# A change to a kernel

A Trainium2 kernel in Tile for eight cores. Each change is traced through the code before it is run; then its result is given, and at the end why.

## The inputs

From the reference program:

~~~python
D_MODEL = 2048
BATCH = 1
SEQ = 256
DEPTH = 1
GRID_W = 64
CTX_LEN = 256
LRU_WIDTH = D_MODEL // 2
LRU_HEADS = 8
LRU_HEAD_DIM = LRU_WIDTH // LRU_HEADS
LRU_C = 8.0
CONV_W = 4
CONV_LEFT = 2
SGU_WIDTH = D_MODEL // 2
SGU_GROUPS = 8
SGU_GROUP_DIM = SGU_WIDTH // SGU_GROUPS
CHUNK = 128
ROWS_PER_CHUNK = CHUNK // GRID_W
MIX_WIDTH = LRU_WIDTH + SGU_WIDTH
IN_WIDTH = 2 * LRU_WIDTH + 2 * SGU_WIDTH
PEER_HEADS = 8
PEER_NKEYS = 128
PEER_EXPERTS = PEER_NKEYS * PEER_NKEYS
PEER_QDIM = 256
PEER_HALF = PEER_QDIM // 2
PEER_TOPK = 16
PEER_BLOCK = 128
N_MOD = 6
EPS = 1e-6
kernel_name = "hybrid_rglru_sgu_peer_prefix_dit"
_drawn_inputs = setup_float32
def setup_float32(seed: int = 0) -> dict:
    key = jax.random.key(0)
    ks = jax.random.split(key, 32)
    f32 = jnp.float32
    D = D_MODEL
    def nrm(k, shape, scale):
        return jax.random.normal(k, shape, f32) * scale
    u_a = jax.random.uniform(ks[14], (DEPTH, 2, LRU_WIDTH), f32, 0.9, 0.999)
    s_a = u_a ** (1.0 / LRU_C)
    lru_lambda = jnp.log(s_a) - jnp.log1p(-s_a)
    return {
        "x": nrm(ks[0], (BATCH, SEQ, D), 1.0),
        "c": nrm(ks[1], (BATCH, D), 1.0),
        "ctx": nrm(ks[2], (BATCH, CTX_LEN, D), 1.0),
        "c_ctx": nrm(ks[3], (D,), 1.0),
        "w_mod": nrm(ks[4], (DEPTH, D, N_MOD * D), D ** -0.5),
        "b_mod": nrm(ks[5], (DEPTH, N_MOD * D), 0.02),
        "norm1_g": 1.0 + nrm(ks[6], (DEPTH, D), 0.02),
        "norm2_g": 1.0 + nrm(ks[7], (DEPTH, D), 0.02),
        "w_in": nrm(ks[8], (DEPTH, D, IN_WIDTH), D ** -0.5),
        "conv_w": nrm(ks[9], (DEPTH, CONV_W, LRU_WIDTH), CONV_W ** -0.5),
        "conv_b": nrm(ks[10], (DEPTH, LRU_WIDTH), 0.02),
        "lru_wa": nrm(ks[11], (DEPTH, 2, LRU_HEADS, LRU_HEAD_DIM, LRU_HEAD_DIM), LRU_HEAD_DIM ** -0.5),
        "lru_ba": nrm(ks[12], (DEPTH, 2, LRU_WIDTH), 0.02),
        "lru_wx": nrm(ks[13], (DEPTH, 2, LRU_HEADS, LRU_HEAD_DIM, LRU_HEAD_DIM), LRU_HEAD_DIM ** -0.5),
        "lru_bx": nrm(ks[15], (DEPTH, 2, LRU_WIDTH), 0.02),
        "lru_lambda": lru_lambda,
        "sgu_w": nrm(ks[16], (DEPTH, SGU_GROUPS, CHUNK, CHUNK), CHUNK ** -0.5),
        "sgu_b": nrm(ks[17], (DEPTH, SGU_GROUPS, CHUNK), 0.02),
        "w_out": nrm(ks[18], (DEPTH, MIX_WIDTH, D), MIX_WIDTH ** -0.5),
        "peer_wq": nrm(ks[19], (DEPTH, D, PEER_HEADS * PEER_QDIM), D ** -0.5),
        "peer_k1": nrm(ks[20], (DEPTH, PEER_HEADS, PEER_NKEYS, PEER_HALF), PEER_HALF ** -0.5),
        "peer_k2": nrm(ks[21], (DEPTH, PEER_HEADS, PEER_NKEYS, PEER_HALF), PEER_HALF ** -0.5),
        "peer_u": nrm(ks[22], (DEPTH, PEER_EXPERTS, D), D ** -0.5),
        "peer_v": nrm(ks[23], (DEPTH, PEER_EXPERTS, D), PEER_HEADS ** -0.5),
        "final_g": 1.0 + nrm(ks[24], (D,), 0.02),
    }
def setup_float32(seed=0):
    import zlib
    import numpy as np
    out = dict(_drawn_inputs(seed))
    spreads = {}
    factors = {'norm1_g': 2.949,
     'norm2_g': 6.639,
     'lru_ba': 8.0,
     'lru_bx': 8.0,
     'sgu_b': 8.0,
     'final_g': 2.917}
    for name, (base, spread) in spreads.items():
        noise = np.random.default_rng([zlib.crc32(name.encode()), seed]).standard_normal(out[name].shape)
        drawn = base * np.exp(spread * noise) if base else spread * noise
        out[name] = __import__('jax').numpy.asarray(drawn.astype(out[name].dtype))
    for name, factor in factors.items():
        out[name] = (out[name] * factor).astype(out[name].dtype)
    return out
def setup_inputs():
    return {k: jnp.asarray(v).astype(jnp.bfloat16) for k, v in setup_float32(0).items()}
~~~

## The kernel

This version passes the check below.

~~~python
import math
from concourse import bass, mybir
from concourse.masks import make_identity
AX = ("core_a", "core_b", "hbm")
BF = mybir.dt.bfloat16
F32 = mybir.dt.float32
U32 = mybir.dt.uint32
A = mybir.AluOpType
AF = mybir.ActivationFunctionType
GROUPS = [list(range(8))]
K = 1024
LN_EXP = "natural_log_exp_and_others"
GELU = "gelu_apprx_tanh_and_others"
EXP_TANH = "exp_and_others"
ET = mybir.EngineType
def input_shard_spec():
    return {
        "x": (None, None, AX),
        "ctx": (None, None, AX),
        "w_in": (None, AX, None),
        "norm1_g": (None, AX),
        "norm2_g": (None, AX),
        "final_g": (AX,),
        "conv_w": (None, None, AX),
        "conv_b": (None, AX),
        "lru_wa": (None, None, AX, None, None),
        "lru_ba": (None, None, AX),
        "lru_wx": (None, None, AX, None, None),
        "lru_bx": (None, None, AX),
        "lru_lambda": (None, None, AX),
        "sgu_w": (None, AX, None, None),
        "sgu_b": (None, AX, None),
        "w_out": (None, None, AX),
        "peer_wq": (None, None, AX),
        "peer_k1": (None, AX, None, None),
        "peer_k2": (None, AX, None, None),
        "peer_u": (None, AX, None),
        "peer_v": (None, AX, None),
    }
def kernel(tc, ins, outs):
    nc = tc.nc
    with (
        tc.sbuf_pool(name="big", bufs=1) as big,
        tc.sbuf_pool(name="small", bufs=1) as sm,
        tc.psum_pool(name="ps", bufs=1) as ps,
        tc.manual_schedule(engines={ET.PE, ET.Activation, ET.DVE, ET.SP}),
    ):
        body(tc, nc, ins, outs, big, sm, ps)
def body(tc, nc, ins, outs, big, sm, ps):
    V, S, T, G = nc.vector, nc.scalar, nc.tensor, nc.gpsimd
    act = S.activation
    sync = mybir.DependencyInfo(mybir.DependencyClass.Sync, mybir.DependencyReason.DATA)
    use_table = S.preload_act_table_set
    bulk = []
    limit = [1572864]
    def load(out, in_, size=262144):
        i = nc.sync.dma_start(out=out, in_=in_)
        total, n = size, len(bulk)
        while n and total <= limit[0]:
            n -= 1
            total += bulk[n][1]
        if total > limit[0]:
            tc.add_manual_dep(i.ins, bulk[n][0].ins.name, sync, reason="bounded queue")
        bulk.append((i, size))
        return i
    def small(out, in_):
        nc.sync.dma_start(out=out, in_=in_)
    nstream = [0]
    def gather(dst, src, pattern, form="repeat", **kw):
        nstream[0] += 1
        with tc.collective(replica_groups=GROUPS, shared_outs=[dst], sems=1, stream=f"s{nstream[0]}") as cc:
            (recv,) = cc.sems
            inc = cc.remote_dma_broadcast_einops(dst, src, remote_sem=recv, **{form: pattern}, **kw)
            cc.wait_inc(recv, inc, acquire=[dst])
    A2A = "R p S f -> S p R f"
    AG = "R p f -> S p R f"
    ZG = "R (i b) f -> S (R i) b f"
    def at(name, shape, dt, off):
        return big.tile(shape, dt, name=name, offset=int(off * K))
    def mm(name, shape=(128, 512), dt=F32):
        return ps.tile(list(shape), dt, name=name, tag="mm", bufs=4)
    def psm(name, shape, dt=F32):
        return ps.tile(list(shape), dt, name=name, tag="sm", bufs=2)
    def ptr(name, shape, dt=BF):
        return ps.tile(list(shape), dt, name=name, tag="tr", bufs=2)
    flip = [0]
    last = [None]
    def evac(dst, src, eng=None):
        flip[0] ^= 1
        if eng is None:
            eng = "AV"[flip[0]]
        last[0] = {"V": V.tensor_copy, "A": S.copy, "P": G.tensor_copy}[eng](dst, src)
        return last[0]
    def hold(i, after):
        tc.add_manual_dep(i.ins, after.ins.name, sync, reason="after the exchange")
    cc_t = sm.tile([128, 2, 16], BF, name="cc_t")
    S.dma_start(out=cc_t[:, 0, :], in_=ins["c"][0].rearrange("(p k) -> p k", k=16))
    S.dma_start(out=cc_t[:, 1, :], in_=ins["c_ctx"].rearrange("(p k) -> p k", k=16))
    xin = at("xin", [128, 2, 2, 256], BF, 40)
    nc.sync.dma_start(out=xin[:, 0], in_=ins["ctx"][0].rearrange("(a p) d -> p a d", p=128))
    S.dma_start(out=xin[:, 1], in_=ins["x"][0].rearrange("(a p) d -> p a d", p=128))
    ng = sm.tile([128, 3, 2], BF, name="ng")
    vr2 = sm.tile([11, 128], BF, name="vr2")
    two = lambda a: a.rearrange("(p h) -> p h", h=2)
    S.dma_start(out=ng[:, 0, :], in_=two(ins["norm1_g"][0]))
    wi = at("wi", [128, 2, 4096], BF, 80)
    wsrc = ins["w_in"][0].rearrange("(p h) n -> p h n", p=128)
    def load_wi(s, hs=(0, 1)):
        for h in hs:
            load(wi[:, h, 1024 * s:1024 * s + 1024], wsrc[:, h, 1024 * s:1024 * s + 1024])
    pid = nc.sync.partition_id()
    wmod = ins["w_mod"][0].rearrange("(p k) n -> p k n", k=16)
    def load_wm(j, off, n=4, after=None):
        t = at(f"wm{j}", [128, 16, 256], BF, off)
        m = 16 // n
        for h in range(n):
            i = load(t[:, m * h:m * h + m, :], wmod[:, m * h:m * h + m, bass.ds(pid * 256 + j * 2048, 256)], 1048576 // n)
            if after is not None and h == 0:
                hold(i, after)
        return t
    bm = sm.tile([1, 6, 256], BF, name="bm")
    wm = {0: load_wm(0, 64, 2)}
    small(bm[:], ins["b_mod"].rearrange("o (j n) -> o j n", j=6)[:, :, bass.ds(pid * 256, 256)])
    wm[1] = load_wm(1, 72)
    limit[0] = 1048576
    load_wi(0)
    load_wi(3)
    wg = at("wg", [128, 4, 128], BF, 48)
    small(wg[:, 0:2, :], ins["lru_wa"][0, :, 0].rearrange("d i j -> i d j"))
    small(wg[:, 2:4, :], ins["lru_wx"][0, :, 0].rearrange("d i j -> i d j"))
    load_wi(1)
    load_wi(2)
    idn = sm.tile([128, 128], BF, name="idn")
    make_identity(nc, idn[:])
    idf = sm.tile([128, 128], F32, name="idf")
    make_identity(nc, idf[:])
    eps = sm.tile([128, 2], F32, name="eps")
    V.memset(eps[:, 0:1], 1e-6)
    V.memset(eps[:, 1:2], -math.log(2.0))
    mhalf = sm.tile([128, 2], F32, name="mhalf")
    V.memset(mhalf[:], -0.5)
    ones256 = at("ones256", [128, 256], BF, 63)
    V.memset(ones256[:], 1.0)
    onef = sm.tile([128, 1], F32, name="onef")
    V.memset(onef[:], 1.0)
    ones = sm.tile([128, 128], BF, name="ones")
    V.memset(ones[:], 1.0)
    brow = sm.tile([1, 4], BF, name="brow")
    V.memset(brow[:], 0.0)
    V.memset(brow[:, 0:1], 1.0)
    V.memset(brow[:, 2:3], 1.0)
    io128 = sm.tile([128, 128], BF, name="io128")
    G.iota(io128[:], [[1, 128]], base=0, channel_multiplier=0, allow_small_or_imprecise_dtypes=True)
    io16 = sm.tile([128, 16], BF, name="io16")
    G.iota(io16[:], [[1, 16]], base=0, channel_multiplier=0, allow_small_or_imprecise_dtypes=True)
    use_table(LN_EXP)
    cf = sm.tile([128, 32], F32, name="cf")
    V.tensor_scalar(cf[:], cc_t[:].rearrange("p a k -> p (a k)"), -80.0, None, A.max)
    ce = sm.tile([128, 32], F32, name="ce")
    act(ce[:], cf[:], AF.Exp, scale=-1.0)
    V.tensor_scalar(ce[:], ce[:], 1.0, None, A.add)
    V.reciprocal(ce[:], ce[:])
    V.tensor_tensor(cf[:], ce[:], cc_t[:].rearrange("p a k -> p (a k)"), A.mult)
    smat = sm.tile([128, 16, 2, 2], BF, name="smat")
    cfv = cf[:].rearrange("p (a k) -> p k a", a=2)
    V.tensor_copy(smat[:, :, :, 0], cfv)
    V.tensor_tensor(smat[:, :, :, 1], cfv, smat[:, :, :, 0], A.subtract)
    xsq = at("xsq", [128, 256], BF, 47)
    sx = sm.tile([128, 4], F32, name="sx")
    for i in range(4):
        act(xsq[:], xin[:, i // 2, i % 2], AF.Square, accum_out=sx[:, i:i + 1])
    sxg = sm.tile([128, 8, 4], F32, name="sxg")
    gather(sxg[:], sx[:], AG)
    r0 = 0
    for name, n in (("conv_w", 4), ("conv_b", 1), ("lru_ba", 2), ("lru_bx", 2), ("lru_lambda", 2)):
        src = ins[name][0]
        G.dma_start(out=vr2[r0:r0 + n, :], in_=src.unsqueeze(0) if name == "conv_b" else src)
        r0 += n
    tx = psm("tx", [128, 2, 256], BF)
    for a in range(2):
        for h in range(2):
            T.transpose(tx[:, h, 128 * a:128 * a + 128], xin[:, 1, a, h:256:2], idn[:])
    xT = at("xT", [128, 2, 256], BF, 46)
    V.tensor_copy(xT[:], tx[:])
    vt = sm.tile([128, 17], F32, name="vt")
    V.tensor_copy(vt[:, 0:2], ng[:, 0, :])
    md = sm.tile([128, 6, 2, 2], F32, name="md")
    pmod = {}
    def mod_mm(j, ks=range(16)):
        first, last_ = j != 4 and j != 3, j != 2 and j != 4
        if ks[0] == 0:
            if j < 2:
                pmod[j] = psm(f"pmod{j}", [128, 2, 4])[:]
            elif j == 2:
                pmod["all"] = ptr("pmod", (128, 3, 2, 4), F32)
            if j >= 2:
                pmod[j] = pmod["all"][:, j - 2]
            for h in range(2):
                T.matmul(pmod[j][:, h, :], bm[:, j, h:256:2], brow[:], start=h == 0 and first, stop=False)
        for k in ks:
            for h in range(2):
                T.matmul(pmod[j][:, h, :], wm[j][:, k, h:256:2],
                         smat[:, k].rearrange("p a b -> p (a b)"), start=False, stop=k == 15 and h == 1 and last_)
    def mod_red(j):
        V.tensor_reduce(md[:, j], pmod[j].rearrange("p h (s b) -> p h s b", b=2), mybir.AxisListType.X, A.add)
    def mod(j):
        mod_mm(j)
        mod_red(j)
    def warm_up(n, src=None, pool=mm):
        w = pool("warm", [128, 256])
        for _ in range(n):
            T.matmul(w[:], idn[:], ones256[:] if src is None else src, start=True, stop=True)
    mod_mm(0)
    mod_mm(1, range(8))
    warm_up(3)
    rx = sm.tile([128, 4], F32, name="rx")
    V.tensor_reduce(rx[:], sxg[:].rearrange("p r f -> p f r"), mybir.AxisListType.X, A.add)
    mod_red(0)
    act(rx[:], rx[:], AF.Ln, scale=1.0 / 2048, bias=eps[:, 0:1])
    act(rx[:], rx[:], AF.Exp, scale=-0.5)
    xn = at("xn", [128, 2, 2, 256], BF, 42)
    tpx = ptr("tpx", [128, 2, 512])
    for i in range(4):
        V.tensor_scalar(xn[:, i // 2, i % 2], xin[:, i // 2, i % 2], rx[:, i:i + 1], None, A.mult)
        for h in range(2):
            T.transpose(tpx[:, h, 128 * i:128 * i + 128], xn[:, i // 2, i % 2, h:256:2], idn[:])
    N1, CW, CB, BA, LAM, N2, FG = 0, 2, 6, 7, 11, 13, 15
    mod_mm(1, range(8, 16))
    mod_red(1)
    warm_up(3)
    pmm = sm.tile([128, 2, 2], F32, name="pmm")
    for h in range(2):
        V.tensor_scalar(pmm[:, h, :], md[:, 1, h, :], 1.0, vt[:, N1 + h:N1 + h + 1], A.add, A.mult)
    hn = at("hn", [128, 2, 512], BF, 44)
    for s in range(2):
        m = 1 - s
        act(hn[:, 0, 256 * s:256 * s + 256], tpx[:, 0, 256 * s:256 * s + 256], AF.Identity, scale=pmm[:, 0, m:m + 1],
            bias=md[:, 0, 0, m:m + 1])
        V.tensor_scalar(hn[:, 1, 256 * s:256 * s + 256], tpx[:, 1, 256 * s:256 * s + 256], pmm[:, 1, m:m + 1],
                        md[:, 0, 1, m:m + 1], A.mult, A.add)
    def proj(name, sec, s, off, eng=None):
        snd = at(f"{name}s", [128, 8, 256], BF, off)
        rcv = at(f"{name}r", [128, 8, 256], BF, off + 20)
        for q in range(4):
            p = mm(f"{name}p", (128, 2, 256))
            for i in range(2):
                c0 = 1024 * sec + 128 * (2 * q + i)
                for h in range(2):
                    T.matmul(p[:, i], wi[:, h, c0:c0 + 128], hn[:, h, 256 * s:256 * s + 256], start=h == 0, stop=h == 1)
            evac(snd[:, 2 * q:2 * q + 2, :], p[:], eng)
        gather(rcv[:], snd[:], A2A, form="rearrange")
        return rcv
    def reduce8(out, rcv):
        for r in range(8):
            T.matmul(out, idn[:], rcv[:, r, :], start=r == 0, stop=r == 7)
    vsn = at("vsn", [128, 8, 256], BF, 16)
    rv_ = at("rv", [128, 8, 256], BF, 36)
    def proj_v(n):
        for q in range(2):
            p = mm("vp", (128, 4, 128))
            for h in range(2):
                T.matmul(p[:].rearrange("p a b -> p (a b)"), hn[:, h, 256 + 128 * n:384 + 128 * n],
                         wi[:, h, 3072 + 512 * q:3584 + 512 * q], start=h == 0, stop=h == 1)
            evac(vsn[:, 4 * q:4 * q + 4, 128 * n:128 * n + 128], p[:], "VA"[n])
    rxc = proj("xc", 0, 0, 0)
    rxl = proj("xl", 0, 1, 4)
    small(ng[:, 1, :], two(ins["norm2_g"][0]))
    small(ng[:, 2, :], two(ins["final_g"]))
    wm[2] = load_wm(2, 152, after=last[0])
    kk = at("kk", [128, 3, 128], BF, 49)
    small(kk[:, 0, :], ins["peer_k1"][0, 0])
    small(kk[:, 1, :], ins["peer_k2"][0, 0])
    small(kk[:, 2, :], ins["sgu_w"][0, 0])
    bs = sm.tile([1, 128], BF, name="bs")
    small(bs[:], ins["sgu_b"][0])
    wm[4] = load_wm(4, 169)
    wm[3] = load_wm(3, 161)
    tv2 = psm("tv2", [128, 11], BF)
    T.transpose(tv2[:], vr2[:], idn[0:11, 0:11])
    V.tensor_copy(vt[:, 2:13], tv2[:])
    spa = sm.tile([128, 2], F32, name="spa")
    spb = sm.tile([128, 2], F32, name="spb")
    act(spa[:], vt[:, LAM:LAM + 2], AF.Abs)
    act(spa[:], spa[:], AF.Exp, scale=-1.0)
    act(spa[:], spa[:], AF.Ln, bias=1.0)
    use_table(GELU)
    kt = sm.tile([128, 3, 128], BF, name="kt")
    xc = at("xc", [128, 2, 256], F32, 96)
    xcb = at("xcb", [128, 2, 256], BF, 98)
    th = at("th", [128, 4, 2, 256], F32, 100)
    av = at("av", [128, 2, 2, 256], F32, 112)
    sq = at("sq", [128, 2, 2, 256], F32, 116)
    bv = at("bv", [128, 2, 2, 256], F32, 120)
    hh = at("hh", [128, 2, 2, 256], F32, 124)
    gg = at("gg", [128, 256], F32, 99)
    gv = at("gv", [128, 2, 128], F32, 108)
    gu = at("gu", [128, 256], F32, 109)
    def conv(s, rcv):
        px = mm(f"px{s}", (128, 256))
        reduce8(px[:], rcv)
        o = xc[:, s]
        act(o, px[:], AF.Identity, scale=vt[:, CW + 2:CW + 3], bias=vt[:, CB:CB + 1])
        for kk_, sh in ((0, -2), (1, -1), (3, 1)):
            a0, a1 = max(0, -sh), 256 - max(0, sh)
            V.scalar_tensor_tensor(o[:, a0:a1], px[:, a0 + sh:a1 + sh], vt[:, CW + kk_:CW + kk_ + 1], o[:, a0:a1],
                                   A.mult, A.add)
        V.tensor_copy(xcb[:, s], o)
    def tanhs(s):
        for i in range(2):
            p = mm(f"gate{s}{i}", (128, 2, 256))
            for d in range(2):
                T.matmul(p[:, d], wg[:, 2 * i + d, :], xcb[:, s], start=True, stop=True)
            for d in range(2):
                act(th[:, 2 * i + d, s], p[:, d], AF.Tanh, scale=0.5, bias=hba[:, 2 * i + d:2 * i + d + 1])
    def inputs(s):
        x = xc[:, s].unsqueeze(1).broadcast_to((128, 2, 256))
        G.tensor_tensor(bv[:, :, s], th[:, 2:4, s], x, A.mult)
        G.tensor_tensor(bv[:, :, s], bv[:, :, s], x, A.add)
    st = sm.tile([128, 2, 6], F32, name="st")
    mv = sm.tile([128, 2, 2], F32, name="mv")
    rs = sm.tile([128, 2], F32, name="rs")
    pmix = psm("pmix", [128, 2, 128])
    proj_v(0)
    hba = sm.tile([128, 4], F32, name="hba")
    V.tensor_scalar(hba[:], vt[:, BA:BA + 4], 0.5, None, A.mult)
    V.tensor_scalar(spb[:], vt[:, LAM:LAM + 2], -1.0, 0.0, A.mult, A.max)
    V.tensor_tensor(spa[:], spa[:], spb[:], A.add)
    V.tensor_scalar(spa[:], spa[:], -4.0, None, A.mult)
    gsn = at("gsn", [128, 8, 256], BF, 8)
    rg_ = at("gr", [128, 8, 256], BF, 28)
    usn = at("usn", [128, 8, 256], BF, 12)
    ru_ = at("ru", [128, 8, 256], BF, 32)
    def part(name, sec, q):
        p = mm(name, (128, 2, 256))
        for i in range(2):
            c0 = 1024 * sec + 128 * (2 * q + i)
            for h in range(2):
                T.matmul(p[:, i], wi[:, h, c0:c0 + 128], hn[:, h, 256:512], start=h == 0, stop=h == 1)
        return p
    def g_part(q):
        p = part("gp", 1, q)
        evac(gsn[:, 2 * q:2 * q + 2, :], p[:], "V")
    conv(0, rxc)
    proj_v(1)
    gather(rv_[:], vsn[:], A2A, form="rearrange")
    conv(1, rxl)
    tanhs(0)
    inputs(0)
    g_part(0)
    g_part(1)
    tanhs(1)
    inputs(1)
    pv = ptr("pv", (128, 256), F32)
    reduce8(pv[:], rv_)
    act(gv[:].rearrange("p a b -> p (a b)"), pv[:], AF.Gelu_apprx_tanh)
    g_part(2)
    for n in range(2):
        V.bn_stats(st[:, n, :], gv[:, n, :])
        V.bn_aggr(mv[:, n, :], st[:, n, :])
    V.tensor_scalar(rs[:], mv[:, :, 1], 1e-6, None, A.add)
    G.tensor_tensor(rs[:], rs[:], mhalf[:], A.pow)
    g_part(3)
    gather(rg_[:], gsn[:], A2A, form="rearrange")
    tk = psm("tk", [128, 3, 128], BF)
    for i in range(3):
        T.transpose(tk[:, i, :], kk[:, i, :], idn[:])
    up = [part("up", 2, q) for q in range(4)]
    u_evac = lambda q, eng: evac(usn[:, 2 * q:2 * q + 2, :], up[q][:], eng)
    use_table(LN_EXP)
    fl = lambda a: a.rearrange("p s t -> p (s t)")
    for d in range(2):
        act(fl(av[:, d]), fl(th[:, d]), AF.Exp, scale=spa[:, d:d + 1], bias=spa[:, d:d + 1])
    for d in range(2):
        V.scalar_tensor_tensor(fl(sq[:, d]), fl(av[:, d]), 0.99999994, fl(av[:, d]), A.min, A.mult)
    u_evac(0, "A")
    for d in range(2):
        act(fl(sq[:, d]), fl(sq[:, d]), AF.Ln, scale=-1.0, bias=1.0)
        act(fl(sq[:, d]), fl(sq[:, d]), AF.Exp, scale=0.5, bias=eps[:, 1:2])
        if d == 0:
            u_sent = u_evac(1, "A")
    def drive(d, s, e=G):
        e.tensor_tensor(bv[:, d, s], bv[:, d, s], sq[:, d, s], A.mult)
    def scan(d, s):
        r = slice(None, None, -1) if d else slice(None)
        init = 0.0 if s == 0 else (hh[:, 1, 0, 0:1] if d else hh[:, 0, 0, 255:256])
        V.tensor_tensor_scan(hh[:, d, s, r], av[:, d, s, r], bv[:, d, s, r], init, A.mult, A.add)
    u_evac(2, "V")
    u_evac(3, "V")
    drive(0, 1)
    gather(ru_[:], usn[:], A2A, form="rearrange")
    drive(1, 1)
    drive(0, 0, V)
    scan(0, 0)
    scan(0, 1)
    wo = at("wo", [128, 16, 256], BF, 185)
    wos = ins["w_out"][0].rearrange("(k p) n -> p k n", p=128)
    for h in range(3):
        i = load(wo[:, 4 * h:4 * h + 4], wos[:, 4 * h:4 * h + 4])
        if h == 0:
            hold(i, u_sent)
    vn = at("vn", [128, 2, 128], BF, 111)
    mod_mm(2)
    mod_mm(4)
    mod_mm(3, range(8))
    S.copy(kt[:], tk[:])
    use_table(GELU)
    for n in range(2):
        V.tensor_scalar(vn[:, n, :], gv[:, n, :], mv[:, n, 0:1], rs[:, n:n + 1], A.subtract, A.mult)
    pg = mm("pg", (128, 256))
    reduce8(pg[:], rg_)
    act(gg[:], pg[:], AF.Gelu_apprx_tanh)
    warm_up(1)
    mod_mm(3, range(8, 16))
    for n in range(2):
        T.matmul(pmix[:, n, :], vn[:, n, :], kt[:, 2, :], start=True, stop=False)
        T.matmul(pmix[:, n, :], ones[0:1, :], bs[:], start=False, stop=True)
    pu = mm("pu", (128, 256))
    reduce8(pu[:], ru_)
    act(gu[:], pu[:], AF.Gelu_apprx_tanh)
    use_table(LN_EXP)
    drive(1, 0, V)
    scan(1, 0)
    scan(1, 1)
    yl = sm.tile([128, 256], BF, name="yl")
    ysum = at("ysum", [128, 256], F32, 110)
    V.tensor_tensor(ysum[:], hh[:, 0, 1], hh[:, 1, 1], A.add)
    V.tensor_tensor(yl[:], ysum[:], gg[:], A.mult)
    yla = at("yla", [128, 8, 256], BF, 68)
    gather(yla[:], yl[:], AG)
    warm_up(10)
    ysg = sm.tile([128, 256], BF, name="ysg")
    ys_ready = V.tensor_tensor(ysg[:], gu[:], pmix[:].rearrange("p a b -> p (a b)"), A.mult)
    V.tensor_copy(vt[:, 13:17], ng[:, 1:3, :].rearrange("p a h -> p (a h)"))
    ysa = at("ysa", [128, 8, 256], BF, 64)
    gather(ysa[:], ysg[:], AG)
    us = ins["peer_u"][0].rearrange("(p k) n -> p k n", p=128)
    vs = ins["peer_v"][0].rearrange("(p k) n -> p k n", p=128)
    ust = {}
    utk = {}
    ON_PE = (0, 1)
    def u_half(k, after=None):
        h = k % 2
        if h == 0:
            ust[k // 2] = at(f"ust{k // 2}", [128, 2, 2048], BF, 128 + 8 * (k // 2 % 3))
        t = ust[k // 2]
        if k not in ON_PE:
            for a in range(4):
                src = us[:, k, 512 * a:512 * a + 512].rearrange("(g j) c -> j g c", g=4)
                load(t[32 * a:32 * a + 32, h].rearrange("j (g c) -> j g c", g=4), src, 131072)
            return
        for g in range(2):
            c = slice(1024 * g, 1024 * g + 1024)
            i = load(t[:, h, c], us[:, k, c])
            if after is not None:
                tc.add_manual_dep(i.ins, after.ins.name, sync, reason="after the exchange")
    def u_load(k2):
        for h in range(2):
            u_half(2 * k2 + h)
    vt_ = [None] * 16
    def v_load(c, after=None):
        t = at(f"v{c}", [128, 2, 2048], BF, 64 + 8 * c)
        for h in range(2):
            for g in range(2):
                i = load(t[:, h, 1024 * g:1024 * g + 1024], vs[:, 2 * c + h, 1024 * g:1024 * g + 1024])
                if after is not None and h == g == 0:
                    hold(i, after)
            vt_[2 * c + h] = t[:, h]
    def u_tr(k, engines, pool=ptr):
        utk[k] = at(f"ut{k}", [128, 16, 128], BF, 4 * k)
        src = ust[k // 2][:, k % 2]
        for g in range(2):
            tp = pool("tpu", [128, 8, 128], BF)
            for j in range(8):
                T.transpose(tp[:, j, :], src[:, 8 * g + j:2048:16], idn[:])
            (V.tensor_copy if engines[g] == "V" else S.copy)(utk[k][:, 8 * g:8 * g + 8, :], tp[:])
    def u_dve(k, parts=1):
        utk[k] = at(f"ut{k}", [128, 8, 128], F32, 4 * k)
        src = ust[k // 2][:].bitcast(F32)[:, k % 2].rearrange("p (g i b) -> p g b i", g=4, b=8)
        dst = utk[k][:].rearrange("p b (g j) -> p g b j", g=4)
        m = 8 // parts
        for q in range(parts):
            V.transpose(dst[:, :, m * q:m * q + m], src[:, :, m * q:m * q + m])
    def u(k):
        if k not in ON_PE:
            u_dve(k)
    def u_cols(k, j):
        if k in ON_PE:
            return utk[k][:, j, :]
        return utk[k][:].bitcast(BF)[:, j // 2, j % 2:256:2]
    wq = at("wq", [128, 16, 256], BF, 177)
    wqs = ins["peer_wq"][0].rearrange("(p b) n -> p b n", b=16)
    hold(load(wo[:, 12:16], wos[:, 12:16]), ys_ready)
    for h in range(4):
        load(wq[:, 4 * h:4 * h + 4], wqs[:, 4 * h:4 * h + 4])
    V.tensor_reduce(md[:, 2:5], pmod["all"][:].rearrange("p j h (s b) -> p j h s b", b=2), mybir.AxisListType.X, A.add)
    a2v = sm.tile([128, 2], F32, name="a2v")
    for h in range(2):
        V.tensor_scalar(a2v[:, h:h + 1], md[:, 4, h, 0:1], 1.0, vt[:, N2 + h:N2 + h + 1], A.add, A.mult)
    x1 = sm.tile([128, 2, 256], F32, name="x1")
    zmf = [at(f"zm{h}", [128, 130], F32, 106 + h) for h in range(2)]
    zgf = [at(f"zg{h}", [128, 8, 130], F32, 152 + 4.0625 * h) for h in range(2)]
    zm = [z[:].bitcast(BF) for z in zmf]
    x1q = at("x1q", [128, 2, 256], BF, 118)
    po = [mm(f"po{h}", (128, 256)) for h in range(2)]
    for k in range(8):
        for h in range(2):
            T.matmul(po[h][:], wo[:, k, h:256:2], yla[:, k, :], start=k == 0, stop=False)
    for h in range(2):
        V.tensor_copy(zm[h][:, 256:257], md[:, 3, h, 0:1])
        V.memset(zm[h][:, 257:258], 0.0)
    V.memset(zmf[0][:, 129:130], 0.0)
    V.memset(zmf[1][:, 129:130], 0.0)
    pss = psm("pss", [128, 1])
    psq = psm("psq", [128, 1])
    for h in range(2):
        for k in range(8):
            T.matmul(po[h][:], wo[:, 8 + k, h:256:2], ysa[:, k, :], start=False, stop=k == 7)
        V.scalar_tensor_tensor(x1[:, h, :], po[h][:], md[:, 2, h, 0:1], xT[:, h, :], A.mult, A.add)
        V.tensor_scalar(zm[h][:, 0:256], x1[:, h, :], a2v[:, h:h + 1], None, A.mult)
        gather(zgf[h][:], zmf[h][:], ZG, sizes={"i": 16})
        act(x1q[:, h, :], x1[:, h, :], AF.Square)
    warm_up(6)
    for t in range(2):
        p1 = (pss, psq)[t]
        for h in range(2):
            T.matmul(p1[:], x1q[:, h, 128 * t:128 * t + 128], ones[:, 0:1], start=h == 0, stop=h == 1)
    ssl = sm.tile([128, 2], F32, name="ssl")
    V.tensor_copy(ssl[:, 0:1], pss[:])
    z_sent = V.tensor_copy(ssl[:, 1:2], psq[:])
    ssg = sm.tile([128, 8, 2], F32, name="ssg")
    gather(ssg[:], ssl[:], AG)
    zg = [z[:].bitcast(BF) for z in zgf]
    warm_up(12)
    u_half(0, z_sent)
    u_half(1)
    u_load(1)
    qT = at("qT", [128, 2, 256], BF, 104)
    qf = at("qf", [128, 2, 256], F32, 112)
    qb = sm.tile([128, 2], F32, name="qb")
    zr = lambda b: zg[b % 2][:, b // 2, 0:257]
    korder = list(range(0, 16, 2)) + list(range(1, 16, 2))
    pq = [mm(f"pq{i}", (128, 257)) for i in range(2)]
    for i in range(2):
        for k in korder:
            T.matmul(pq[i][:], wq[:, k, 128 * i:128 * i + 128], zr(k), start=k == 0, stop=k == 15)
        if i:
            break
        ssr = sm.tile([128, 2], F32, name="ssr")
        V.tensor_reduce(ssr[:], ssg[:].rearrange("p r f -> p f r"), mybir.AxisListType.X, A.add)
        prs = psm("prs", [128, 256])
        for t in range(2):
            ssb = at(f"ssb{t}", [128, 128], F32, 116 + t / 2)
            V.tensor_copy(ssb[:], ssr[:, t:t + 1].broadcast_to((128, 128)))
            T.matmul(prs[:, 128 * t:128 * t + 128], ssb[:], idf[:], start=True, stop=True)
        rstd = sm.tile([128, 256], F32, name="rstd")
        act(rstd[:], prs[:], AF.Ln, scale=1.0 / 2048, bias=eps[:, 0:1])
        act(rstd[:], rstd[:], AF.Exp, scale=-0.5)
    zn = at("zn", [128, 2, 8, 257], BF, 176.5)
    for b in range(2):
        G.tensor_copy(zn[:, b, :, 256:257], zg[b][:, :, 256:257])
        for g in range(2):
            r = slice(4 * g, 4 * g + 4)
            G.tensor_tensor(zn[:, b, r, 0:256], zg[b][:, r, 0:256], rstd[:].unsqueeze(1).broadcast_to((128, 4, 256)),
                            A.mult)
    for i in range(2):
        p = pq[i]
        V.tensor_copy(qb[:, i:i + 1], p[:, 256:257])
        V.tensor_tensor(qf[:, i, :], p[:, 0:256], rstd[:], A.mult)
        V.tensor_scalar(qT[:, i, :], qf[:, i, :], qb[:, i:i + 1], None, A.add)
    v16 = sm.tile([128, 2, 2, 16], F32, name="v16")
    i16 = sm.tile([128, 2, 2, 16], U32, name="i16")
    c16 = sm.tile([128, 2, 16], F32, name="c16")
    f16 = sm.tile([128, 2, 16], U32, name="f16")
    psc = []
    u_tr(0, "AA")
    limit[0] = 1048576
    u_load(2)
    for t in range(2):
        p = psm(f"psc{t}", (128, 2, 128))
        for i in range(2):
            T.matmul(p[:, i, :], qT[:, i, 128 * t:128 * t + 128], kt[:, i, :], start=True, stop=True)
        psc.append(p)
    u_tr(1, "AA", mm)
    steps = []
    def do(fn, *a, **kw):
        steps.append(lambda: fn(*a, **kw))
    def top16(*groups):
        for a in (0, 8):
            for val, idx, src, tmp in groups:
                do(V.max, val[:, a:a + 8], tmp if a else src)
            for val, idx, src, tmp in groups:
                do(V.max_index, idx[:, a:a + 8], val[:, a:a + 8], tmp if a else src)
            for val, idx, src, tmp in groups:
                if not a:
                    do(V.match_replace, tmp, val[:, 0:8], src, -3.0e38)
    sct = [at(f"sct{t}", [128, 2, 128], F32, 160.5 + t) for t in range(2)]
    cand = [at(f"cand{t}", [128, 16, 16], F32, 162.5 + t) for t in range(2)]
    ctmp = [at(f"ctmp{t}", [128, 256], F32, 164.5 + t) for t in range(2)]
    eqs = [at(f"eq{i}", [128, 32, 16], BF, 166.5 + i) for i in range(2)]
    for t in range(2):
        top16(*((v16[:, t, i], i16[:, t, i], psc[t][:, i, :], sct[t][:, i]) for i in range(2)))
    for t in range(2):
        do(V.tensor_tensor, cand[t][:], v16[:, t, 0].unsqueeze(2).broadcast_to((128, 16, 16)),
           v16[:, t, 1].unsqueeze(1).broadcast_to((128, 16, 16)), A.add)
    top16(*((c16[:, t], f16[:, t], cand[t][:].rearrange("p a b -> p (a b)"), ctmp[t][:]) for t in range(2)))
    ge = sm.tile([128, 2, 16], F32, name="ge")
    gs = sm.tile([128, 2], F32, name="gs")
    do(V.tensor_tensor, ge[:], c16[:], c16[:, :, 0:1].broadcast_to((128, 2, 16)), A.subtract)
    for t in range(2):
        do(act, ge[:, t], ge[:, t], AF.Exp, accum_out=gs[:, t:t + 1])
    do(use_table, GELU)
    n_softmax = len(steps)
    rt = sm.tile([128, 2, 3, 16], BF, name="rt")
    i16f = sm.tile([128, 2, 2, 16], BF, name="i16f")
    do(G.tensor_copy, i16f[:].rearrange("p i t a -> p t i a"), i16[:])
    ab = sm.tile([128, 2, 2, 16], U32, name="ab")
    do(V.tensor_scalar, ab[:, 0], f16[:], 4, None, A.logical_shift_right)
    do(V.tensor_scalar, ab[:, 1], f16[:], 15, None, A.bitwise_and)
    abf = sm.tile([128, 64, 2], BF, name="abf")
    do(V.tensor_copy, abf[:], ab[:].rearrange("p i t j -> p (i t j)").unsqueeze(2).broadcast_to((128, 64, 2)))
    esel = sm.tile([128, 2, 2, 16], U32, name="esel")
    eself = sm.tile([128, 32], F32, name="eself")[:]
    b4 = (128, 32, 8, 2)
    io4 = io16[:].rearrange("p (a b) -> p a b", b=2).unsqueeze(1).broadcast_to(b4)
    def select(i, e):
        eq = eqs[i]
        e4 = eq[:].rearrange("p (t j) a -> p t j a", j=16)
        pick = i16f[:, i].unsqueeze(2).broadcast_to((128, 2, 16, 16))
        do(V.tensor_tensor, eq[:].rearrange("p g (a b) -> p g a b", b=2), io4,
           abf[:, 32 * i:32 * i + 32].unsqueeze(2).broadcast_to(b4), A.is_equal)
        do(e.tensor_tensor, e4, e4, pick, A.mult)
        for n in (8, 4, 2):
            do(e.tensor_tensor, eq[:, :, 0:n], eq[:, :, 0:n], eq[:, :, n:2 * n], A.add)
        total = eself if e is G else esel[:, i].rearrange("p t j -> p (t j)")
        do(e.tensor_tensor, total.unsqueeze(2), eq[:, :, 0:1], eq[:, :, 1:2], A.add)
        if e is G:
            do(G.tensor_copy, esel[:, i].rearrange("p t j -> p (t j)"), total)
    select(1, G)
    n_pool = len(steps)
    do(V.reciprocal, gs[:], gs[:])
    do(V.tensor_tensor, rt[:, :, 2, :], ge[:], gs[:].unsqueeze(2).broadcast_to((128, 2, 16)), A.mult)
    select(0, V)
    eu = sm.tile([128, 4, 2, 16], U32, name="eu")
    do(V.tensor_scalar, eu[:, 0], esel[:, 0], 112, None, A.bitwise_and)
    do(V.tensor_scalar, eu[:, 1], esel[:, 0], 15, 3, A.bitwise_and, A.logical_shift_left)
    do(V.tensor_scalar, eu[:, 2], esel[:, 1], 15, None, A.bitwise_and)
    do(V.tensor_scalar, eu[:, 3], esel[:, 1], 4, None, A.logical_shift_right)
    for j in range(2):
        do(V.tensor_tensor, rt[:, :, j, :], eu[:, j], eu[:, 2 + j], A.add)
    actb = at("actb", [128, 16, 256], BF, 168.5)
    ub = sm.tile([128, 16], F32, name="ub")
    gsend = [at(f"gsend{h}", [128, 8, 16, 16], BF, 120 + 4 * h) for h in range(2)]
    grecv = [at(f"grecv{h}", [128, 8, 16, 16], BF, (185, 16.25)[h]) for h in range(2)]
    rgd = sm.tile([128, 3, 64], BF, name="rgd")
    iob = io128[:].rearrange("p (a b) -> p a b", b=2).unsqueeze(1).broadcast_to((128, 8, 64, 2))
    oh = {}
    def route():
        prt = psm("prt", [16, 3, 256], BF)
        for t in range(2):
            for j in range(3):
                T.transpose(prt[:, j, 128 * t:128 * t + 128], rt[:, t, j, :], idn[:])
        rts = at("rts", [16, 3, 512], BF, 112)
        S.copy(rts[:].rearrange("s j (t b) -> s (j t) b", b=2),
               prt[:].rearrange("s j t -> s (j t)").unsqueeze(2).broadcast_to((16, 768, 2)))
        gather(rgd[:], rts[:], "R s j (S t) -> S (R s) j t", form="rearrange")
    def onehot(c):
        sl = lambda j: rgd[:, j, 16 * c:16 * c + 16].rearrange("p (t b) -> p t b", b=2).unsqueeze(2).broadcast_to((128, 8, 64, 2))
        off = (160.5, 164.5, 152, 156)[c]
        ohb = at(f"ohb{c}", [128, 8, 64, 2], BF, off)
        oha = at(f"oha{c}", [128, 8, 64, 2], BF, off + 2)
        oh[c] = (ohb, oha)
        parts = [
            lambda: V.tensor_tensor(oha[:], iob, sl(0), A.is_equal),
            lambda: (G if c % 2 else V).tensor_tensor(oha[:], oha[:], sl(2), A.mult),
            lambda: V.tensor_tensor(ohb[:], iob, sl(1), A.is_equal),
        ]
        return parts
    def gates(c, engines=(S, S)):
        ohb, oha = oh[c]
        for g in range(2):
            p = mm(f"pG{c}{g}", (128, 4, 128))
            for t in range(4):
                T.matmul(p[:, t, :], ohb[:, 4 * g + t].rearrange("p a b -> p (a b)"),
                         oha[:, 4 * g + t].rearrange("p a b -> p (a b)"), start=True, stop=True)
            t0 = 8 * (c % 2) + 4 * g
            i = (V.tensor_copy if engines[g] is V else S.copy)(gsend[c // 2][:].rearrange("p c k t -> p t (c k)")[:, t0:t0 + 4, :], p[:])
        return i
    def send_gates(h):
        gather(grecv[h][:].rearrange("p r k t -> p r (k t)"), gsend[h][:].rearrange("p c k t -> p c (k t)"),
               "R p S f -> S p R f", form="rearrange")
    N_RAW = 3
    N_EV = 5
    raw = at("raw", [128, N_RAW, 256], F32, 112)
    def gelu(k):
        src = actb[:, k, :] if k < N_EV else pact[k][:, 0:256]
        if k >= N_EV:
            S.copy(ub[:, k:k + 1], pact[k][:, 256:257])
        act(actb[:, k, :], src, AF.Gelu_apprx_tanh, bias=ub[:, k:k + 1])
    def gate(k):
        for h in range(2):
            a = actb[:, k, :].rearrange("p (r h t) -> p h r t", r=8, h=2)[:, h]
            V.tensor_tensor(a, a, grecv[h][:, :, k, :], A.mult)
    n_gelu = n_gate = 0
    vq = list(range(8))
    pact = {}
    def evac_act(k):
        S.copy(ub[:, k:k + 1], pact[k][:, 256:257])
        if k < N_RAW:
            S.copy(raw[:, k], pact[k][:, 0:256])
            G.tensor_tensor(actb[:, k, :], raw[:, k], rstd[:], A.mult)
        else:
            S.copy(actb[:, k, :], pact[k][:, 0:256])
    def step(n):
        for _ in range(min(n, len(steps))):
            steps.pop(0)()
    for k in range(16):
        if k == 0:
            step(10)
            u(2)
            step(5)
            u(3)
            step(5)
            u_load(3)
            u_load(4)
            v_load(vq.pop(0))
        p = pact[k] = mm("pact", (128, 257)) if k < 12 else psm("pact", (128, 257))
        for n, j in enumerate(korder if k < 4 else range(16)):
            T.matmul(p[:], u_cols(k, j), zr(j) if k < N_RAW else zn[:, j % 2, j // 2], start=n == 0, stop=n == 15)
            if k == 13 and n == 7:
                gates(2)
                gates_sent = gates(3, (S, V))
        if k == 8:
            route()
            for c in range(2):
                v_load(vq.pop(0))
            u(10)
            u(11)
            u(12)
            ohs = [onehot(c) for c in range(4)]
            for c, n in ((1, 0), (1, 1), (3, 0), (3, 1), (0, 0), (0, 1), (0, 2), (1, 2)):
                ohs[c][n]()
            u(13)
            for c, n in ((2, 0), (2, 1), (2, 2), (3, 2)):
                ohs[c][n]()
            u(14)
        if k + 2 in ON_PE:
            u_tr(k + 2, "AA")
        if 1 <= k <= N_EV:
            evac_act(k - 1)
        if k == 2:
            step(2)
            u(4)
            step(6)
            u(5)
            u_load(5)
            step(4)
        if k == 4:
            u(6)
            step(n_pool - 32)
            u(7)
            u_load(6)
            u(8)
            step(100)
            u_dve(9, 2)
            u_load(7)
            v_load(vq.pop(0))
        if k >= 5:
            while n_gelu < k:
                gelu(n_gelu)
                n_gelu += 1
        if k == 12:
            for c in (0, 1):
                gates(c)
            send_gates(0)
        if k == 13:
            send_gates(1)
            u(15)
        if k >= 14:
            while n_gate < n_gelu - 1:
                gate(n_gate)
                n_gate += 1
    gelu(15)
    while n_gate < 16:
        gate(n_gate)
        n_gate += 1
    for c in vq:
        v_load(c, gates_sent if c == vq[0] else None)
    wm[5] = load_wm(5, 128)
    use_table(LN_EXP)
    ops = [at("op0", [128, 8, 2, 128], BF, 24)]
    rgs = [at("rg0", [128, 8, 2, 128], BF, 8.25)]
    flat = lambda a: a[:].rearrange("p s h t -> p s (h t)")
    vcol = lambda k, j: vt_[k][:, 256 * (j // 2) + j % 2:256 * (j // 2) + 256:2]
    def first_half():
        acc = [mm(f"acc{q}", (128, 4, 128)) for q in range(4)]
        for k in range(16):
            for j in range(16):
                T.matmul(acc[j // 4][:, j % 4], vcol(k, j), actb[:, k, 0:128], start=k == 0 and j % 4 == 0,
                         stop=k == 15 and j % 4 == 3)
        mod5(range(8))
        for q in range(4):
            evac(ops[0][:, 2 * q:2 * q + 2].rearrange("p s h t -> p (s h t)"), acc[q][:].rearrange("p a t -> p (a t)"))
        gather(flat(rgs[0]), flat(ops[0]), A2A, form="rearrange")
        mod5(range(8, 16))
    m5 = at("m5acc", [128, 256], F32, 57)
    def mod5(ks):
        for k in ks:
            if k == 0:
                V.tensor_scalar(m5[:], wm[5][:, 0], cf[:, 0:1], None, A.mult)
            else:
                V.scalar_tensor_tensor(m5[:], wm[5][:, k], cf[:, k:k + 1], m5[:], A.mult, A.add)
    def mod5_sum(acc):
        p = ptr("pmod5", (128, 2, 1), F32)
        for h in range(2):
            T.matmul(p[:, h], acc[:, h:256:2], onef[:], start=True, stop=False)
            T.matmul(p[:, h], bm[:, 5, h:256:2], brow[:, 0:1], start=False, stop=True)
        V.tensor_copy(md[:, 5, :, 0:1], p[:])
    op1 = [at(f"op1{h}", [128, 8, 128], BF, 28 + 2 * h) for h in range(2)]
    rg1 = [at(f"rg1{h}", [128, 8, 128], BF, 12.25 + 2 * h) for h in range(2)]
    def second_half(h, between):
        for s in range(8):
            p = psm("pout", (128, 128)) if h == 0 and s < 4 else mm("pout", (128, 128))
            for k in range(16):
                T.matmul(p[:], vcol(k, 2 * s + h), actb[:, k, 128:256], start=k == 0, stop=k == 15)
            evac(op1[h][:, s, :], p[:], "A")
            if s in between:
                between[s]()
        gather(rg1[h][:], op1[h][:], A2A, form="rearrange")
    fgs = [None, None]
    state = {}
    def finish(t, h):
        if h == 0:
            state[t] = dict(
                x2=at(f"x2{t}", [128, 2, 128], F32, 44 + t),
                x2q=at(f"x2q{t}", [128, 2, 128], BF, 43 + t / 2),
                x2b=at(f"x2b{t}", [128, 2, 128], BF, 46 + t / 2),
                finf=at(f"fin{t}", [128, 130], F32, 41 + t),
            )
            V.memset(state[t]["finf"][:, 129:130], 0.0)
        x2, x2q, x2b, finf = (state[t][n] for n in ("x2", "x2q", "x2b", "finf"))
        if (t, h) == (1, 1):
            p = mm(f"psum{t}{h}", (128, 128))
            for r in range(8):
                T.matmul(p[:], idn[:], rg1[h][:, r], start=r == 0, stop=r == 7)
        else:
            p = at(f"psum{t}{h}", [128, 128], F32, 48 + t + h / 2)
            parts = rgs[0][:, :, h] if t == 0 else rg1[h][:]
            V.tensor_reduce(p[:], parts.rearrange("p r t -> p t r"), mybir.AxisListType.X, A.add)
        V.scalar_tensor_tensor(x2[:, h], p[:], md[:, 5, h, 0:1], x1[:, h, 128 * t:128 * t + 128], A.mult, A.add)
        V.tensor_scalar(x2b[:, h], x2[:, h], vt[:, FG + h:FG + h + 1], None, A.mult)
        act(x2q[:, h, :], x2[:, h], AF.Square)
    def emit(t, h):
        x2, x2q, x2b, finf = (state[t][n] for n in ("x2", "x2q", "x2b", "finf"))
        fin = finf[:].bitcast(BF)[:, 0:256].rearrange("t (p h) -> t h p", h=2)
        tf = ptr(f"tf{t}{h}", [128, 128])
        T.transpose(tf[:], x2b[:, h], idn[:])
        V.tensor_copy(fin[:, h], tf[:])
        if h == 0:
            return
        pf = psm(f"pf{t}", [128, 1])
        for i in range(2):
            T.matmul(pf[:], x2q[:, i, :], ones[:, 0:1], start=i == 0, stop=i == 1)
        S.copy(finf[:, 128:129], pf[:])
        fgs[t] = at(f"fg{t}", [128, 8, 130], F32, 4.125 * t)
        gather(fgs[t][:], finf[:], AG)
    def output(t):
        fgf = fgs[t]
        fg = fgf[:].bitcast(BF)
        fs = sm.tile([128, 1], F32, name=f"fs{t}")
        V.tensor_reduce(fs[:], fgf[:, :, 128:129].rearrange("p r f -> p f r"), mybir.AxisListType.X, A.add)
        act(fs[:], fs[:], AF.Ln, scale=1.0 / 2048, bias=eps[:, 0:1])
        act(fs[:], fs[:], AF.Exp, scale=-0.5)
        ot = at(f"ot{t}", [128, 8, 256], BF, 33 + 4 * t)
        for e, r in (("A", slice(6, 8)), ("V", slice(0, 2)), ("V", slice(2, 4)), ("V", slice(4, 6))):
            if e == "A":
                act(ot[:, r], fg[:, r, 0:256], AF.Copy, scale=fs[:, 0:1])
            else:
                V.tensor_scalar(ot[:, r], fg[:, r, 0:256], fs[:, 0:1], None, A.mult)
            (S if e == "A" else nc.sync).dma_start(
                out=outs[0][0, 128 * t:128 * t + 128, 256 * r.start:256 * r.stop],
                in_=ot[:, r].rearrange("p r d -> p (r d)"))
    first_half()
    def both():
        finish(0, 0)
        finish(0, 1)
    def both_out():
        emit(0, 0)
        emit(0, 1)
    second_half(0, {5: lambda: mod5_sum(m5), 6: both})
    second_half(1, {1: both_out, 2: lambda: finish(1, 0), 4: lambda: output(0), 6: lambda: emit(1, 0)})
    finish(1, 1)
    emit(1, 1)
    output(1)
~~~

## The check

Each version is built for the chip and then run in the instruction-level simulator with its race detector on. The run must end, and the outputs must be finite and agree with the reference within bounds. A version can fail by a data race, a semaphore race, a deadlock, NaN or inf, wrong values, a read of memory that it has not written, or a refusal by the build. The simulator fills memory that was never written with NaN and refuses most reads of bytes that still belong to an earlier tile. Tile gives a tile its slot at its first write; tiles of one tag take their slots in the order in which the code first writes them, while other ready work may be reordered; a deadlock over slots is found when the kernel is built.

## Change 1, to the kernel above

~~~diff
--- before.py
+++ after.py
@@ -462,7 +462,7 @@
         for h in range(2):
             for g in range(2):
                 i = load(t[:, h, 1024 * g:1024 * g + 1024], vs[:, 2 * c + h, 1024 * g:1024 * g + 1024])
-                if after is not None and h == g == 0:
+                if after is not None and (h, g) == (1, 0):
                     hold(i, after)
             vt_[2 * c + h] = t[:, h]
     def u_tr(k, engines, pool=ptr):
@@ -723,7 +723,7 @@
             u_load(3)
             u_load(4)
             v_load(vq.pop(0))
-        p = pact[k] = mm("pact", (128, 257)) if k < 12 else psm("pact", (128, 257))
+        p = pact[k] = mm("pact", (128, 257)) if k < 12 or k == 14 else psm("pact", (128, 257))
         for n, j in enumerate(korder if k < 4 else range(16)):
             T.matmul(p[:], u_cols(k, j), zr(j) if k < N_RAW else zn[:, j % 2, j // 2], start=n == 0, stop=n == 15)
             if k == 13 and n == 7:
@@ -731,8 +731,7 @@
                 gates_sent = gates(3, (S, V))
         if k == 8:
             route()
-            for c in range(2):
-                v_load(vq.pop(0))
+            v_load(vq.pop(0))
             u(10)
             u(11)
             u(12)
@@ -860,7 +859,7 @@
         pf = psm(f"pf{t}", [128, 1])
         for i in range(2):
             T.matmul(pf[:], x2q[:, i, :], ones[:, 0:1], start=i == 0, stop=i == 1)
-        S.copy(finf[:, 128:129], pf[:])
+        act(finf[:, 128:129], pf[:], AF.Copy, scale=1.0 / 2048)
         fgs[t] = at(f"fg{t}", [128, 8, 130], F32, 4.125 * t)
         gather(fgs[t][:], finf[:], AG)
     def output(t):
@@ -868,8 +867,7 @@
         fg = fgf[:].bitcast(BF)
         fs = sm.tile([128, 1], F32, name=f"fs{t}")
         V.tensor_reduce(fs[:], fgf[:, :, 128:129].rearrange("p r f -> p f r"), mybir.AxisListType.X, A.add)
-        act(fs[:], fs[:], AF.Ln, scale=1.0 / 2048, bias=eps[:, 0:1])
-        act(fs[:], fs[:], AF.Exp, scale=-0.5)
+        G.tensor_scalar(fs[:], fs[:], 1e-6, -0.5, A.add, A.pow)
         ot = at(f"ot{t}", [128, 8, 256], BF, 33 + 4 * t)
         for e, r in (("A", slice(6, 8)), ("V", slice(0, 2)), ("V", slice(2, 4)), ("V", slice(4, 6))):
             if e == "A":
~~~

### Trace

1. The diff, hunk by hunk.
 - `v_load`: the `hold` moves from the load with h=0, g=0 to the one with h=1, g=0.
 - `pact`: k=14 moves from tag "sm" (2 slots) to tag "mm" (4 slots).
 - k==8: one `vq.pop(0)` instead of two, so one V tile loads later.
 - `emit`: `S.copy` becomes an `act` Copy with scale 1/2048, from `pf` to `finf[:, 128:129]`.
 - `output`: Ln and Exp on ScalarE become one `G.tensor_scalar` add, pow on `fs`.

2. V tiles. Pops are now k=0 (c=0), k=4 (c=1) and k=8 (c=2), leaving `vq` = [3,4,5,6,7] where it was [4..7]. The closing loop `for c in vq` loads all five and fills `vt_[6]` to `vt_[15]`. `first_half()` is called after that loop, and its `vcol(6, j)` finds a tile. Every pair 0..15 is filled exactly once.

3. Does the late v3 land on live bytes? v3 lies at 64+24 = 88 to 96 KiB, since 2·2048·2 B = 8 KiB. The earlier owner there is `wi` (80 to 96), last read by the "up" projections, long before k=8. `xc` begins at 96 and is untouched by v3. v4 (96 to 104) through v7 (120 to 128) keep their earlier position relative to each other and come after the held load.

4. The moved hold. With `c == vq[0]` now 3, v3's two h=0 loads go out without waiting for `gates_sent`; the load (1,0) waits. Could the unheld loads hit `gsend` (120 to 128)? They write only 88 to 92. v7, which reuses `gsend`, follows the held load on SP, and Tile also tracks the overlap with the sends' reads. `gates_sent` is assigned at k=13, n=7, before the loop uses it. Its producer is the DVE copy of gates(3), which depends on PE, and on `rgd` for its operands; none of that needs v3 or anything later on SP. No cycle forms.

5. The byte-bounded queue in `load` walks `bulk` backward and adds a dependency on an earlier load only. Postponing v3 does not change which earlier load is named, always an already issued one.

6. "mm" slots near k=14. pact8 to pact11 fill four; gelu(8) to gelu(11) are emitted by k=12, before gates(0) and gates(1) take the four slots. At k=13 n=7, pG20, pG21, pG30 and pG31 follow, each after an evacuation of pG00 to pG11. pact14 then needs one of those four evacuated: ACT copies three and DVE the last, each waiting only for PE matmuls already issued. Nothing ahead of them on ACT or DVE reads pact14, so PE proceeds.

7. After it come acc0 to acc3. Three take the remaining slots, the fourth pact14's. Its last reader is gelu(14), emitted at k=15 under `while n_gelu < k`, before `first_half()`. Does gelu(14) wait on acc? It reads pact14 and `ub` only. No circle. Size: 257·4 = 1028 B in a 2 KiB bank.

8. "sm" slots: pact12, pact13, then pact15 takes pact12's, whose gelu(12) is emitted at k=13. The first pout follows pact13 (gelu(13) at k=14), the next pact15 (gelu(15) after the loop). Each release precedes its next writer.

9. `act(finf..., AF.Copy, scale=1/2048)`: PSUM input, fp32 SBUF output, immediate scale. The Trainium skill states that copy sits in every table set, so no set is missed. `finf` is written before `gather(fgs[t][:], finf[:], AG)`, as formerly.

10. Arithmetic: eight cores' partials, each over 2048, sum to the mean square; adding 1e-6 and raising to -0.5 equals the old exp(-0.5·ln(sum/2048 + 1e-6)). The scaling is applied once. The base is positive, so no NaN.

11. Is the new Pool operation legal? `fs` is SBUF fp32 [128,1] with immediates; no PSUM operand. pow runs on Pool already in `G.tensor_tensor(rs[:], rs[:], mhalf[:], A.pow)`. The Trainium skill does not say whether the two-operation scalar form with pow is accepted there; a small residual doubt.

12. Ordering of `fs`: DVE reduce, Pool in place, then ACT and DVE scale reads. Tile orders these by semaphore. Pool is outside the manual-schedule set and its new instruction waits only on the reduce of an already sent gather; no later send feeds it.

13. Weighing: nothing fails in the printed lines. The riskiest new access is pact14 in an "mm" slot, closed by gelu(14) preceding `first_half()`; next is Pool's tensor_scalar pow. The forecast is a pass.

Verdict before the run: it passes the check (chance of passing: 88 in 100).

### Result

The version was refused by the build.

~~~text
AssertionError: tensor_scalar on nc.gpsimd: op0=add and op1=pow must each be one of bypass, add, subtract, mult, max, min, is_equal, is_gt, is_ge, is_le, is_lt, the Pool engine's TENSOR_SCALAR op set (neuron-cc: NCC_IXCG966 "Instruction engine check failed (Pool)"; a bit-vector op pair is a Vector-engine-only form there, NCC_IBIR766). not_equal and the bit-vector ops run on nc.vector.tensor_scalar; divide, pow, mod and abs_max on neither engine's tensor_scalar
~~~

## Trying a fix

The build refuses `tensor_scalar on nc.gpsimd`: `op0=add and op1=pow` must each be in Pool's TENSOR_SCALAR set, which has add but not pow. The call is the new `G.tensor_scalar(fs[:], fs[:], 1e-6, -0.5, A.add, A.pow)` in `output`, the line of the change that sets it off. Step 11 left this as a small doubt and took the legal `G.tensor_tensor` pow as support, but that is another instruction form. The message also rules out pow in VectorE's `tensor_scalar`, so changing the engine would not help. The repair has to add 1e-6 and raise to -0.5 in accepted forms. The `rs` lines already do this: `V.tensor_scalar` adds, then `G.tensor_tensor` takes `mhalf` as exponent. `mhalf[:, 0:1]` holds -0.5 and matches `fs` at [128, 1]. No other printed tensor_scalar uses pow, and Ln and Exp stay removed.

~~~diff
--- before.py
+++ after.py
@@ -868,5 +868,6 @@
         fs = sm.tile([128, 1], F32, name=f"fs{t}")
         V.tensor_reduce(fs[:], fgf[:, :, 128:129].rearrange("p r f -> p f r"), mybir.AxisListType.X, A.add)
-        G.tensor_scalar(fs[:], fs[:], 1e-6, -0.5, A.add, A.pow)
+        V.tensor_scalar(fs[:], fs[:], 1e-6, None, A.add)
+        G.tensor_tensor(fs[:], fs[:], mhalf[:, 0:1], A.pow)
         ot = at(f"ot{t}", [128, 8, 256], BF, 33 + 4 * t)
         for e, r in (("A", slice(6, 8)), ("V", slice(0, 2)), ("V", slice(2, 4)), ("V", slice(4, 6))):
~~~

Both forms already build for `rs`, and the shapes agree at [128, 1] fp32 in SBUF. The mean square is scaled once and stays positive, so the result equals the old reciprocal root. Tile orders reduce, add, pow and the readers of `fs`; no new tile takes space. The refusal may have hidden a fault in the `pact` slots or the later V tile, but recounting the four "mm" slots and the bytes from 88 to 96 KiB shows none. Chance of passing: 91 in 100.

The patched version passed the check.

The run confirms that both new lines build and that the patched version passes, with Ln and Exp still gone from `output`; it was not run on a chip. The patch cures the fault. It gives up only the single Pool instruction: the add now runs on VectorE, and Pool's pow waits for it. The moved hold, the pact14 slot and the later V tile passed together, and no run tested one alone.

## Why change 1 failed

The rule that decides the case belongs to the instruction form, not to the engine alone: one form can refuse an op that another form takes on the same engine. The build's message gives the op set of `tensor_scalar` and complains of the ops alone, not of operand memory, shapes or order; the `G.tensor_tensor` pow that builds shows that the other form differs. Before the change, `output` used Ln and Exp on ScalarE and asked for no pow at all.

On a chip. The build refuses this version, so no program exists and nothing reaches a chip.

The trace in hindsight. Step 11 went wrong. It reached the right line and asked the right question, then let a `G.tensor_tensor` precedent vouch for another instruction form. The printed code held a hint: the earlier pow spends a memset tile, `mhalf`, on a constant exponent and leaves its 1e-6 to a separate `V.tensor_scalar`, where one two-operation `tensor_scalar` would have needed neither. The hint alone is not proof; the op set itself comes from the message.

Step 13 then said that nothing fails in the printed lines, which is false, and ranked the pact14 slot as the riskiest access and Pool's pow second, the wrong way round. The edits that steps 2 to 9 weigh are all in the patched version, and it passes; step 10's arithmetic holds there too. Step 12's single Pool instruction never ran; what ran is a VectorE add followed by a Pool pow, again between the reduce and the readers of `fs`.

To carry over. When a change moves an operation into a new instruction form or onto another engine, check each op against the set that this form accepts on that engine; the same op in a `tensor_tensor` there does not show that `tensor_scalar` takes it.
